# A change to a kernel

A Trainium2 kernel in Tile. Each change is traced through the code before it is run; then its result is given, and at the end why.

## The inputs

From the reference program:

~~~python
D_MODEL = 1024
BATCH = 1
SEQ = 256
DEPTH = 2
CHUNK = 64
Q_BLOCK = 128
EPS = 1e-6
ROPE_BASE = 10000.0
RET_HEADS = 4
RET_DK = 128
RET_DV = 256
RET_QK = RET_HEADS * RET_DK
RET_V = RET_HEADS * RET_DV
LRU_WIDTH = D_MODEL
LRU_BLOCKS = 8
LRU_BW = LRU_WIDTH // LRU_BLOCKS
CONV_W = 4
LRU_C = 8.0
FOX_HEADS = 8
FOX_DH = 128
FOX_W = FOX_HEADS * FOX_DH
D_FF = 4 * D_MODEL
N_BRANCH = 3
SPLITS = (RET_QK, RET_QK, RET_V, RET_V, LRU_WIDTH, LRU_WIDTH, FOX_W, FOX_W, FOX_W, FOX_HEADS, N_BRANCH * D_MODEL)
D_IN = 2 * RET_QK + 2 * RET_V + 2 * LRU_WIDTH + 3 * FOX_W + FOX_HEADS + N_BRANCH * D_MODEL
kernel_name = 'chunk_causal_hybrid_retention_rglru_fox_block'
_drawn_inputs = setup_inputs
def setup_inputs(seed: int = 0) -> dict:
    key = jax.random.key(seed)
    ks = jax.random.split(key, 28)
    f32 = jnp.float32
    L, D = DEPTH, D_MODEL
    def nrm(k, shape, scale):
        return jax.random.normal(k, shape, f32) * scale
    a0 = jax.random.uniform(ks[14], (L, LRU_WIDTH), f32, 0.9, 0.999)
    s = a0 ** (1.0 / LRU_C)
    lam = jnp.log(s) - jnp.log1p(-s)
    return {
        'x': nrm(ks[0], (BATCH, SEQ, D), 1.0),
        'c': nrm(ks[1], (BATCH, D), 1.0),
        'ada_w': nrm(ks[2], (L, D, 6 * D), D ** -0.5),
        'ada_b': nrm(ks[3], (L, 6 * D), 0.02),
        'norm_pre_mix': 1.0 + nrm(ks[4], (L, D), 0.05),
        'norm_post_mix': 1.0 + nrm(ks[5], (L, D), 0.05),
        'norm_pre_mlp': 1.0 + nrm(ks[6], (L, D), 0.05),
        'norm_post_mlp': 1.0 + nrm(ks[7], (L, D), 0.05),
        'w_in': nrm(ks[8], (L, D, D_IN), D ** -0.5),
        'conv_w': nrm(ks[9], (L, CONV_W, LRU_WIDTH), CONV_W ** -0.5),
        'conv_b': nrm(ks[10], (L, LRU_WIDTH), 0.02),
        'lru_w_a': nrm(ks[11], (L, LRU_BLOCKS, LRU_BW, LRU_BW), LRU_BW ** -0.5),
        'lru_b_a': nrm(ks[12], (L, LRU_WIDTH), 0.02),
        'lru_w_x': nrm(ks[13], (L, LRU_BLOCKS, LRU_BW, LRU_BW), LRU_BW ** -0.5),
        'lru_b_x': nrm(ks[15], (L, LRU_WIDTH), 0.02),
        'lru_lambda': lam,
        'fox_b_f': jax.random.uniform(ks[16], (L, FOX_HEADS), f32, 1.0, 5.0),
        'ret_w_o': nrm(ks[17], (L, RET_V, D), RET_V ** -0.5),
        'lru_w_o': nrm(ks[18], (L, LRU_WIDTH, D), LRU_WIDTH ** -0.5),
        'fox_w_o': nrm(ks[19], (L, FOX_W, D), FOX_W ** -0.5),
        'w_out': nrm(ks[20], (L, D, D), D ** -0.5),
        'mlp_w1': nrm(ks[21], (L, D, D_FF), D ** -0.5),
        'mlp_w2': nrm(ks[22], (L, D_FF, D), D_FF ** -0.5),
    }
def setup_inputs(seed=0):
    import zlib
    import numpy as np
    out = dict(_drawn_inputs(seed))
    spreads = {}
    factors = {'conv_b': 3.109, 'lru_b_a': 34.473, 'lru_b_x': 8.0}
    for name, (base, spread) in spreads.items():
        noise = np.random.default_rng([zlib.crc32(name.encode()), seed]).standard_normal(out[name].shape)
        drawn = base * np.exp(spread * noise) if base else spread * noise
        out[name] = jnp.asarray(drawn.astype(out[name].dtype))
    for name, factor in factors.items():
        out[name] = (out[name] * factor).astype(out[name].dtype)
    return out
~~~

## The kernel

This version passes the check below.

~~~python
import math
from contextlib import ExitStack
import numpy as np
import concourse.bass as bass
import concourse.tile as tile
from concourse import mybir
from concourse._compat import with_exitstack
F32 = mybir.dt.float32
F32R = mybir.dt.float32r
I32 = mybir.dt.int32
BF16 = mybir.dt.bfloat16
AF = mybir.ActivationFunctionType
ALU = mybir.AluOpType
PSUM = bass.MemoryType.PSUM
KH = 4
NRAW = 5
NHL = 4
PL = None
ROW_SLOTS = {('rv', 0): (PL, PL), ('qk', 0): (PL, PL), ('rv', 1): ('T1', 'T2'), ('qk', 1): ('T3', 'T4'),
             ('rv', 2): (PL, PL), ('qk', 2): (PL, PL), ('rv', 3): ('T8', 'T10'), ('qk', 3): ('T5', 'T9')}
SLOTS = {('lru', 0): ('T3', 'T4'),
         ('rv', 0): ('T2', PL), ('rv', 1): (PL, PL), ('rv', 2): (PL, 'T6'), ('rv', 3): ('T9', 'T10'),
         ('w_o', 0): ('T5', 'T6'), ('w_o', 3): ('T8', 'T9'),
         ('w1', 0): ('T10', PL), ('w1', 1): (PL, PL), ('w1', 2): (PL, 'T6'), ('w1', 3): ('T5', 'T8'),
         ('w2', 14): ('T6', 'T9'), ('w2', 15): ('T10', 'T1')}
TRN = 3
TRF = (0, 3)
PIN = True
DEEP = ('w1', 'w2', 'w_f')
SPARE_SLOTS = (PL, PL, PL, PL, 'T6', 'T9', 'T10')
P = 128
D = 1024
KD = D // P
S = 256
L = 2
FF = 4 * D
NH_R = 4
NH_F = 8
C = 256
EPS = 1e-6
QSCALE = 128 ** -0.5
GELU_C = math.sqrt(2.0 / math.pi)
PARTS = {'sh_m': 0, 'sc_m': 1, 'gt_m': 2, 'sh_f': 3, 'sc_f': 4, 'gt_f': 5}
W_IN = {'rq': (0, 512), 'rk': (512, 512), 'rv': (1024, 1024), 'rg': (2048, 1024), 'lx': (3072, 1024),
        'ly': (4096, 1024), 'fq': (5120, 1024), 'fk': (6144, 1024), 'fv': (7168, 1024),
        'g0': (8200, 1024), 'g1': (9224, 1024), 'g2': (10248, 1024)}
FF_OFF = 8192
VEC = {}
_o = 0
for _n, _w in (('ada_b', 48), ('pre_mix', 8), ('post_mix', 8), ('pre_mlp', 8), ('post_mlp', 8), ('conv_w', 32),
               ('conv_b', 8), ('b_a', 8), ('b_x', 8), ('lam', 8), ('b_f', 8)):
    VEC[_n] = (_o, _w)
    _o += _w
NVEC = _o
CON = {}
_o = 0
for _n, _w in (('ident', 128), ('cos', 256), ('sin', 256), ('dec', NH_R * 256), ('mask', 256), ('tri', 256)):
    CON[_n] = (_o, _w)
    _o += _w
NCON = _o
def mix_order(l):
    first = 'g0 g0 g0 lx g0 lx g1 lx g1 lx lru' if l == 0 else \
            'rv rv rv rv rq rk g0 rq rk g0 lx g0 lx g0 lx g1 lx lru g1'
    rest = 'rg rg rg rg g1 w_r w_r w_r w_r g1 ly ly ly ly fq w_l w_l w_l w_l fv fv fv fv fq fq fq fk fk fk fk g2 g2 g2 ' \
           'g2 w_f w_f w_f w_f w_o w_o w_o w_o'
    order = first.split() + rest.split()
    return [(n, order[:i].count(n)) for i, n in enumerate(order)]
def mlp_order():
    w1 = lambda g: [('w1', 4 * g + c) for c in range(4)]
    w2 = lambda g: [('w2', 4 * g + c) for c in range(4)]
    return w1(0) + w1(1) + w2(0) + w1(2) + w2(1) + w1(3) + w2(2) + w2(3)
def wide(name, cix):
    return name in ('rv', 'w_o', 'w2') or (name == 'w1' and cix < 4)
def weight_order():
    order = [o for c in range(4) for o in (('ada', 0, 'sc_m', c), ('ada', 0, 'sh_m', c), ('rows', 0, 'rv', c),
                                           ('rows', 0, 'qk', c))]
    def spread(l, gem, ada, lo, hi):
        at = [lo + (hi - lo) * i // max(len(ada), 1) for i in range(len(ada))]
        for i, (n, c) in enumerate(gem):
            order.append(('gemm', l, n, c))
            while at and at[0] <= i:
                at.pop(0)
                order.append(ada.pop(0))
        assert not ada
    for l in range(L):
        n = len(mix_order(l))
        spread(l, mix_order(l), [('ada', l, p, c) for p in ('gt_m', 'sc_f', 'sh_f') for c in range(4)], n - 25, n - 8)
        parts = [(l, 'gt_f')] + ([(l + 1, 'sc_m'), (l + 1, 'sh_m')] if l + 1 < L else [])
        spread(l, mlp_order(), [('ada',) + p + (c,) for p in parts for c in range(4)], 5, 25)
    return order
ORDER = weight_order()
@with_exitstack
def trunk_kernel(ctx, tc, x, c, vec, con, ffw, wts, out):
    nc = tc.nc
    cpool = ctx.enter_context(tc.tile_pool(name="cpool", bufs=1))
    wp = ctx.enter_context(tc.tile_pool(name="wp", bufs=2))
    up = ctx.enter_context(tc.tile_pool(name="up", bufs=1))
    tp = ctx.enter_context(tc.tile_pool(name="tp", bufs=2))
    sp = ctx.enter_context(tc.tile_pool(name="sp", bufs=2))
    pg = ctx.enter_context(tc.tile_pool(name="pg", bufs=2, space=PSUM))
    pa = ctx.enter_context(tc.tile_pool(name="pa", bufs=4, space=PSUM))
    dp = ctx.enter_context(tc.tile_pool(name="dp", bufs=2, space=bass.MemoryType.DRAM))
    pz = ctx.enter_context(tc.tile_pool(name="pz", bufs=2, space=PSUM))
    V, A, T = nc.vector, nc.scalar, nc.tensor
    csb = cpool.tile([P, NCON], F32, name="csb")
    vsb = cpool.tile([P, L, NVEC], F32, name="vsb")
    sir = cpool.tile([P, D], F32, name="sir")
    xs = cpool.tile([P, 2, D], F32, name="xs")
    ccol = sp.tile([P, KD], F32, name="ccol")
    nc.sync.dma_start(ccol, c)
    nc.sync.dma_start(csb[:, :P], con[:, :P])
    for t in range(2):
        nc.sync.dma_start(xs[:, t, :], x[t])
    nc.sync.dma_start(vsb, vec)
    def cn(name):
        o, w = CON[name]
        return csb[:, o:o + w]
    def vc(l, name):
        o, w = VEC[name]
        return vsb[:, l, o:o + w]
    ident = cn('ident')
    ones = cpool.tile([P, P], F32, name="ones")
    V.memset(ones, 1.0)
    col1 = cpool.tile([P, 1], F32, name="col1")
    V.memset(col1, 1.0)
    mhalf = cpool.tile([P, 8], F32, name="mhalf")
    V.memset(mhalf, -0.5)
    lf = cpool.tile([P, 2, P], F32, name="lf")
    V.memset(lf, 0.0)
    NPT = 2
    pth = [cpool.tile([P, 512], F32R, name=f"pth{i}") for i in range(NPT)]
    ptl = [cpool.tile([P, 512], F32R, name=f"ptl{i}") for i in range(NPT)]
    sel = cpool.tile([P, NH_F, P], F32R, name="sel")
    def log1p(e, n):
        d = sp.tile([P, 16], F32, name="lp_d", tag="lp_d")[:, :n]
        z = sp.tile([P, 16], F32, name="lp_z", tag="lp_z")[:, :n]
        w = sp.tile([P, 16], F32, name="lp_w", tag="lp_w")[:, :n]
        p = sp.tile([P, 16], F32, name="lp_p", tag="lp_p")[:, :n]
        V.tensor_scalar(d, e, 2.0, None, ALU.add)
        V.reciprocal(d, d)
        V.tensor_tensor(z, e, d, ALU.mult)
        V.tensor_tensor(w, z, z, ALU.mult)
        V.tensor_scalar(p, w, 1.0 / 15, None, ALU.mult)
        for k in (13, 11, 9, 7, 5, 3):
            V.scalar_tensor_tensor(p, p, 1.0 / k, w, ALU.add, ALU.mult)
        V.scalar_tensor_tensor(p, p, 1.0, z, ALU.add, ALU.mult)
        return p
    def rstd(total, n, scale, eng=nc.gpsimd):
        v = sp.tile([P, 8], F32, name="rs_v", tag="rs_v")[:, :n]
        r = sp.tile([P, 8], F32, name="rs_r", tag="rs_r", bufs=4)[:, :n]
        eng.tensor_scalar(v, total, scale, EPS, ALU.mult, ALU.add)
        nc.gpsimd.tensor_tensor(r, v, mhalf[:, :n], ALU.pow)
        return r
    def sumsq(ms, sq, first, last):
        nc.gpsimd.tensor_tensor(sq[:, 0, :], sq[:, 0, :], sq[:, 1, :], ALU.add)
        for j in range(2):
            T.matmul(ms[:, j:j + 1], sq[:, 0, j * P:(j + 1) * P], col1, start=(first and j == 0),
                     stop=(last and j == 1), skip_group_check=True)
    pos = [0]
    def raw_half(i, extra=None):
        n = C if extra is None else C + NH_F
        t = wp.tile([P, KH, n], F32, name="wraw", tag="wraw", bufs=NRAW)
        src = wts[pos[0], i]
        if extra is None:
            nc.sync.dma_start(t.rearrange("p k c -> p (k c)"), src)
        else:
            nc.sync.dma_start(t[:, :, :C], src.rearrange("p (k c) -> p k c", k=KH))
            nc.sync.dma_start(t[:, :, C:], extra[:, i * KH:(i + 1) * KH, :])
        return t
    spare = [0]
    def load_split(l, name, cix, rows=False, between=None):
        parts = []
        for i in range(2):
            t = raw_half(i, ffw[l] if (name, cix) == ('fv', 0) else None)
            n = t.shape[-1]
            if rows:
                own = ROW_SLOTS[name, cix][i]
            elif (name, cix) in SLOTS:
                own = SLOTS[name, cix][i]
            elif name in ('w1', 'w2') and (name, cix) < ('w2', 12):
                own = SPARE_SLOTS[spare[0] % len(SPARE_SLOTS)]
                spare[0] += 1
            else:
                own = PL
            if own:
                both = U(own, [P, 2, KH, C], F32R, "wown")
                hi, lo = both[:, 0], both[:, 1]
            else:
                hi = wp.tile([P, KH, n], F32R, name="whi", tag="whi", bufs=NHL)
                lo = wp.tile([P, KH, n], F32R, name="wlo", tag="wlo", bufs=NHL)
            A.copy(hi, t)
            if between and i == 0:
                between()
            V.tensor_tensor(lo, t, hi.bitcast(F32), ALU.subtract)
            parts.append((hi, lo))
        pos[0] += 1
        if rows:
            return [[p.rearrange("p (k j) c -> p k (j c)", k=2) for p in hl] for hl in parts]
        if wide(name, cix):
            parts = [[p.rearrange("p (k j) c -> p k (j c)", k=2) for p in hl] for hl in parts]
            return [(parts[k // 2][0][:, k % 2, :], parts[k // 2][1][:, k % 2, :]) for k in range(KH)]
        return [(parts[k // KH][0][:, k % KH, :], parts[k // KH][1][:, k % KH, :]) for k in range(KD)]
    mods = {l: cpool.tile([P, 48], F32, name=f"mod{l}") for l in range(L)}
    def silu_rows():
        th = sp.tile([P, KD], F32, name="cth")
        A.activation(th, ccol, AF.Tanh, scale=0.5)
        V.scalar_tensor_tensor(th, th, 1.0, ccol, ALU.add, ALU.mult)
        for j, copy in ((0, A.copy), (1, V.tensor_copy)):
            ps = pa.tile([P, 4, P], F32, name="crp", tag="a")
            for k in range(4):
                T.transpose(ps[:, k, :], th[:, 4 * j + k:4 * j + k + 1].to_broadcast([P, P]), ident)
            copy(sir[:, j * 512:(j + 1) * 512], ps.rearrange("p k c -> p (k c)"))
    def mod_bias(l, o, n, src):
        V.tensor_tensor(mods[l][:, o:o + n], src, vc(l, 'ada_b')[:, o:o + n], ALU.add)
    def ada_step(l, part, cix):
        m = sp.tile([P, 2], F32, name="mcol")
        for j in range(2):
            t = raw_half(j).rearrange("p k c -> p (k c)")
            V.scalar_tensor_tensor(t, t, 0.5, sir, ALU.mult, ALU.mult, accum_out=m[:, j:j + 1])
        pos[0] += 1
        mod_bias(l, PARTS[part] * 8 + 2 * cix, 2, m)
    ahead = []
    def prefetch(n=2):
        while len(ahead) < n and pos[0] < len(ORDER):
            o = ORDER[pos[0]]
            if o[0] == 'gemm':
                ahead.append((o[1:], load_split(*o[1:])))
            else:
                ada_step(*o[1:])
    def weight(l, name, cix):
        prefetch(3 if name in DEEP else 2)
        key, w = ahead.pop(0)
        assert key == (l, name, cix), (key, l, name, cix)
        return w
    sides = []
    BAR = object()
    class Side:
        def __init__(self, gen, *after):
            self.gen, self.after, self.done = gen, after, False
            sides.append(self)
        def step(self):
            if any(not a.done for a in self.after):
                return BAR
            c = next(self.gen, None)
            if c is None:
                self.done = True
                sides.remove(self)
                return 0.0
            return c
    def side(budget=None):
        if budget is None:
            while sides:
                sides[0].step()
            return
        i = 0
        while budget > 0 and i < len(sides):
            n, c = len(sides), sides[i].step()
            if c is BAR:
                i += 1
            elif len(sides) == n:
                budget -= c
    def finish(s):
        while not s.done:
            for x in sides[:sides.index(s) + 1]:
                x.step()
    def mod(l, part):
        return mods[l][:, PARTS[part] * 8:PARTS[part] * 8 + 8]
    def mm3(ps, ah, al, bh, bl, start, stop, **kw):
        T.matmul(ps, ah, bh, start=start, stop=False, **kw)
        T.matmul(ps, ah, bl, start=False, stop=False, **kw)
        T.matmul(ps, al, bh, start=False, stop=stop, **kw)
    def gemm(w, xh, xl, ps=None, start=True, stop=True):
        if ps is None:
            ps = pg.tile([P, 2, S], F32, name="ps", tag="g")
        for k in range(KD):
            for m in range(2):
                ms = slice(m * P, (m + 1) * P)
                mm3(ps[:, m, :], w[k][0][:, ms], w[k][1][:, ms], xh[:, k, :], xl[:, k, :],
                    start and k == 0 and m == 0, stop and k == KD - 1 and m == 1, skip_group_check=True)
        return ps
    def gemm_n(w, xh, xl, ps=None):
        if ps is None:
            ps = pg.tile([P, 2, C], F32, name="ps", tag="g")
        for k in range(KD):
            for t in range(2):
                tk = slice(t * P, (t + 1) * P)
                own = type(ps) is list
                mm3(ps[t] if own else ps[:, t, :], xh[:, k, tk], xl[:, k, tk], w[k][0], w[k][1],
                    k == 0 and (own or t == 0), k == KD - 1 and (own or t == 1), skip_group_check=True)
        return ps
    def gemm_wide(i, w, xh, xl, ps, t, start, stop):
        tk = slice(t * P, (t + 1) * P)
        for k in range(KH):
            kx = KH * (i // 2) + k
            mm3(ps, xh[:, kx, tk], xl[:, kx, tk], w[k][0], w[k][1], start and kx == 0, stop and kx == KD - 1)
    def quad_banks(*pools):
        return [[pool.tile([P, 512], F32, name="ps", tag=tag) for j in range(2)] for pool, tag in pools]
    def last_quad(ws, xh, xl, nm, banks, start):
        for t in range(2):
            for i in range(4):
                if (t, i) == (1, 3):
                    nm.transposes(0)
                gemm_wide(i, ws[i], xh, xl, banks[t][i % 2], t, start, True)
            for j in range(2):
                nm.chunk(banks[t][j], j, t)
            nm.finish(t)
    def first_quad(l, name, nm, evac):
        ws = [weight(l, name, i) for i in range(4)]
        banks = quad_banks((pg, "g"), (pa, "a"))
        for t in range(2):
            for i in range(4):
                if (t, i) == (0, 3):
                    nm.transposes(1)
                gemm_wide(i, ws[i], *nm.h, banks[t][i % 2], t, True, True)
            for j in range(2):
                evac(banks[t][j], t, j)
    def U(tag, shape, dt, name):
        return up.tile(shape, dt, name=name, tag=tag)
    def tmp(tag, name, dt=F32, shape=(P, 2, S), **kw):
        return tp.tile(list(shape), dt, name=name, tag=tag, **kw)
    def pre_scale(l, sub, a):
        V.scalar_tensor_tensor(a, mod(l, 'sc_' + sub), 1.0, vc(l, 'pre_mix' if sub == 'm' else 'pre_mlp'),
                               ALU.add, ALU.mult)
    def new_h():
        return (U("hh", [P, KD, S], F32R, "hh"), U("hl", [P, KD, S], F32R, "hl"))
    def square_sum(x, acc):
        j = tp.tile([P, D], BF16, name="junk", tag="t0")[:, :x.shape[-1]]
        A.activation(j, x, AF.Square, accum_out=acc)
    def transposed(x, k0, out, pin=False):
        pt = pz.tile([P, 4, P], F32, name="xT", tag="z")
        for k in range(4):
            i = T.transpose(pt[:, k, :], x[:, (k0 + k) * P:(k0 + k + 1) * P], ident)
            if pin and k == 0:
                tc.keep_in_program_order(i)
        out(pt, k0)
    def first_rows():
        silu_rows()
        xn = U("T6", [P, 2, D], F32, "xn")
        xr = U("T7", [P, KD, S], F32, "xr")
        def norm(t):
            ss = sp.tile([P, 1], F32, name="ss1")
            square_sum(xs[:, t, :], ss)
            r = rstd(ss, 1, 1.0 / D)
            V.tensor_scalar(xn[:, t, :], xs[:, t, :], r, None, ALU.mult)
            for k0 in (0, 4):
                transposed(xn[:, t, :], k0, lambda pt, k0: A.copy(xr[:, k0:k0 + 4, t * P:(t + 1) * P], pt))
        a = sp.tile([P, KD], F32, name="a0")
        hh, hl = new_h()
        for s in range(4):
            for t, part in enumerate(('sc_m', 'sh_m')):
                if s == 0:
                    norm(t)
                ada_step(0, part, s)
            ks = slice(2 * s, 2 * s + 2)
            sh = mod(0, 'sh_m')
            def rows():
                V.scalar_tensor_tensor(a[:, ks], mod(0, 'sc_m')[:, ks], 1.0, vc(0, 'pre_mix')[:, ks], ALU.add,
                                       ALU.mult)
                for k in (2 * s, 2 * s + 1):
                    f = tmp("t1", "hf")
                    A.activation(hh[:, k, :], xr[:, k, :], AF.Identity, bias=sh[:, k:k + 1], scale=a[:, k:k + 1])
                    V.tensor_scalar(f[:, 0, :], xr[:, k, :], a[:, k:k + 1], sh[:, k:k + 1], ALU.mult, ALU.add)
                    V.tensor_tensor(hl[:, k, :], f[:, 0, :], hh[:, k, :].bitcast(F32), ALU.subtract)
            w = load_split(0, 'rv', s, True, rows)
            if s == 0:
                rv = [[pool.tile([P, 2, C], F32, name="rvp", tag=tag) for pool, tag in ((pg, "g"), (pz, "z"))]
                      for t in range(2)]
                qk = [[pa.tile([P, 2, S], F32, name="qkp", tag="a") for i in range(2)] for j in range(2)]
            for j in range(2):
                for t in range(2):
                    tk = slice(t * P, (t + 1) * P)
                    for kk in range(2):
                        k = 2 * s + kk
                        mm3(rv[t][j].rearrange("p h c -> p (h c)"), hh[:, k, tk], hl[:, k, tk], w[j][0][:, kk, :],
                            w[j][1][:, kk, :], k == 0, k == KD - 1)
            w = load_split(0, 'qk', s, True)
            if s == 3:
                nc.sync.dma_start(csb[:, P:5 * P], con[:, P:5 * P])
                prefetch(1)
                nc.sync.dma_start(csb[:, 5 * P:], con[:, 5 * P:])
            for j in range(2):
                for i in range(2):
                    for kk in range(2):
                        k = 2 * s + kk
                        for m in range(2):
                            cs = slice((2 * i + m) * P, (2 * i + m + 1) * P)
                            mm3(qk[j][i][:, m, :], w[j][0][:, kk, cs], w[j][1][:, kk, cs], hh[:, k, :], hl[:, k, :],
                                k == 0 and m == 0, k == KD - 1 and m == 1, skip_group_check=True)
        return (hh, hl), rv, qk
    class Norms:
        def __init__(self, l, sub, nxt, tags):
            self.nxt = nxt
            n = 24 if nxt else 8
            cols = sp.tile([P, 24], F32, name="rcols")
            V.tensor_tensor(cols[:, 0:8], mod(l, 'gt_' + sub), vc(l, 'post_mix' if sub == 'm' else 'post_mlp'),
                            ALU.mult)
            if nxt:
                pre_scale(*nxt, cols[:, 8:16])
                V.tensor_copy(cols[:, 16:24], mod(nxt[0], 'sh_' + nxt[1]))
            pt = pz.tile([24, P], F32, name="rT", tag="z")
            T.transpose(pt[:n, :], cols[:, :n], ident)
            row = sp.tile([24, P], F32, name="rrow", bufs=1)
            A.copy(row[:n], pt[:n])
            d = dp.tile([24, P], F32, name="drow")
            nc.sync.dma_start(d[:n], row[:n])
            r1 = U(tags[0], [P, 2, D], F32, "rows1")
            self.g = r1[:, 0, :]
            def spread(dst, i):
                src = d[8 * i:8 * i + 8].rearrange("a b -> (a b)")[None, :].to_broadcast([P, D])
                nc.sync.dma_start(dst, src)
            spread(self.g, 0)
            if nxt:
                r2 = U(tags[1], [P, 2, D], F32, "rows2")
                self.a, self.sh = r1[:, 1, :], r2[:, 0, :]
                spread(self.a, 1)
                spread(self.sh, 2)
                self.tmp = r2[:, 1, :]
            self.y = U(tags[2], [P, 2, D], F32, "y")
            self.ss = sp.tile([P, 2, 2], F32, name="ss")
            self.h = None
        def chunk(self, ps, i, t):
            cs = slice(i * 2 * C, (i + 1) * 2 * C)
            square_sum(ps, self.ss[:, t, i:i + 1])
            if i == 1:
                s1 = sp.tile([P, 1], F32, name="s1")
                nc.gpsimd.tensor_tensor(s1, self.ss[:, t, 0:1], self.ss[:, t, 1:2], ALU.add)
                self.r = rstd(s1, 1, 1.0 / D)
            V.tensor_tensor(self.y[:, t, cs], ps, self.g[:, cs], ALU.mult)
        def finish(self, t):
            xt = xs[:, t, :]
            for cs in (slice(0, 512), slice(512, D)):
                V.scalar_tensor_tensor(xt[:, cs], self.y[:, t, cs], self.r, xt[:, cs], ALU.mult, ALU.add)
                if not self.nxt:
                    nc.sync.dma_start(out[t][:, cs], xt[:, cs])
            if not self.nxt:
                return
            if self.h is None:
                self.h = new_h()
            hh, hl = self.h
            s2 = sp.tile([P, 1], F32, name="s2")
            square_sum(xt, s2)
            V.tensor_tensor(self.tmp, xt, self.a, ALU.mult)
            r = rstd(s2, 1, 1.0 / D)
            for cs in (slice(0, 512), slice(512, D)):
                f = self.tmp[:, cs]
                V.scalar_tensor_tensor(f, f, r, self.sh[:, cs], ALU.mult, ALU.add)
        def transposes(self, t):
            if not self.nxt:
                return
            hh, hl = self.h
            tk = slice(t * P, (t + 1) * P)
            def put(pt, k0):
                ks = slice(k0, k0 + 4)
                A.copy(hh[:, ks, tk], pt)
                V.tensor_tensor(hl[:, ks, tk], pt, hh[:, ks, tk].bitcast(F32), ALU.subtract)
            for k0 in (0, 4):
                transposed(self.tmp, k0, put, PIN)
    sp2 = cpool.tile([P, L, 8], F32, name="sp2")
    sp4 = cpool.tile([P, L, 8], F32, name="sp4")
    hba = cpool.tile([P, L, 8], F32, name="hba")
    hbx = cpool.tile([P, L, 8], F32, name="hbx")
    def late_consts():
        pin = tc.keep_in_program_order
        for t in pth + ptl:
            pin(A.copy(t[:, 0:P], lf[:, 0, :]))
        for i in range(NH_F):
            pin(A.mul(sel[:, i, :], ident[:, i:i + 1].to_broadcast([P, P]), -1.0))
        lam = vsb[:, :, VEC['lam'][0]:VEC['lam'][0] + 8]
        e = sp.tile([P, L, 8], F32, name="lam_e")
        pin(A.activation(e, lam, AF.Abs))
        A.activation(e, e, AF.Exp, scale=-1.0)
        p = log1p(e.rearrange("p l k -> p (l k)"), 16).rearrange("p (l k) -> p l k", l=L)
        n = sp.tile([P, L, 8], F32, name="lam_n")
        pin(V.tensor_scalar(n, lam, -1.0, 0.0, ALU.mult, ALU.max))
        V.scalar_tensor_tensor(n, p, 2.0, n, ALU.mult, ALU.add)
        V.tensor_scalar(sp2, n, 2.0, None, ALU.mult)
        V.tensor_scalar(sp4, n, -4.0, None, ALU.mult)
        pin(V.tensor_scalar(hba, vsb[:, :, VEC['b_a'][0]:VEC['b_a'][0] + 8], 0.5, None, ALU.mult))
        pin(V.tensor_scalar(hbx, vsb[:, :, VEC['b_x'][0]:VEC['b_x'][0] + 8], 0.5, None, ALU.mult))
    ptc = [0]
    def next_pt():
        i = ptc[0] % NPT
        ptc[0] += 1
        return pth[i], ptl[i]
    LONG = ('lx', 'ly')
    BUDGET = {'lx': 0.6, 'rq': 0.8, 'rk': 0.8, 'rv': 1.6, 'g0': 3.0, 'rg': 1.4, 'w_r': 2.4, 'ly': 0.8, 'g1': 3.0,
              'w_l': 1.7, 'fq': 2.4, 'fv': 2.4, 'fk': 2.4, 'g2': 3.0, 'w_f': 1.2, 'w_o': 1.0}
    def mixer(l, nm, h=None, rvp=None, qkp=None):
        hh, hl = h or nm.h
        def G(name, i, x=None, natural=False):
            side(BUDGET[name])
            w = weight(l, name, i)
            ps = pa.tile([P, 2, S], F32, name="ps", tag="a") if name in LONG else None
            return (gemm_n if natural else gemm)(w, *(x or (hh, hl)), ps)
        def pair(i):
            return slice(2 * i, 2 * i + 2)
        def lo(out, x, hi):
            V.tensor_tensor(out, x, hi.bitcast(F32), ALU.subtract)
        u = U("T6", [P, KD, S], F32, "lru_u")
        ta = U("T7", [P, KD, S], F32, "lru_t")
        aa = U("T8", [P, KD, S], F32, "lru_a")
        wc = vc(l, 'conv_w').rearrange("p (i k) -> p i k", i=4)
        wl = []
        def lru_gates(i):
            ks = pair(i)
            uh = tmp("uh", "uh", F32R, bufs=1)
            ul = tmp("ul", "ul", F32R, bufs=1)
            A.copy(uh, u[:, ks, :])
            lo(ul, u[:, ks, :], uh)
            yield 0.6
            yield BAR
            pss = []
            for g in range(2):
                ps = pa.tile([P, 2, S], F32, name="lg", tag="a")
                pss.append(ps)
                for m in range(2):
                    k = 2 * i + m
                    cs = slice(g * P, (g + 1) * P)
                    mm3(ps[:, m, :], wl[0][k][0][:, cs], wl[0][k][1][:, cs], uh[:, m, :], ul[:, m, :], True, True)
            ti = tmp("t1", "ti")
            for m in range(2):
                k = 2 * i + m
                A.activation(aa[:, k, :], pss[0][:, m, :], AF.Tanh, bias=hba[:, l, k:k + 1], scale=0.5)
                A.activation(ti[:, m, :], pss[1][:, m, :], AF.Tanh, bias=hbx[:, l, k:k + 1], scale=0.5)
                A.activation(ta[:, k, :], aa[:, k, :], AF.Tanh, bias=sp2[:, l, k:k + 1], scale=sp2[:, l, k:k + 1])
                A.activation(aa[:, k, :], aa[:, k, :], AF.Exp, bias=sp4[:, l, k:k + 1], scale=sp4[:, l, k:k + 1])
            V.scalar_tensor_tensor(u[:, ks, :], ti, 1.0, u[:, ks, :], ALU.add, ALU.mult)
            yield 0.6
            V.scalar_tensor_tensor(aa[:, ks, :], aa[:, ks, :], 1.0, ta[:, ks, :], ALU.add, ALU.mult)
            yield 0.6
            V.tensor_scalar(aa[:, ks, :], aa[:, ks, :], -1.0, 1.0, ALU.mult, ALU.add)
            V.tensor_scalar(ta[:, ks, :], ta[:, ks, :], 0.0, None, ALU.max)
            yield 0.7
        def recurrence():
            tc.keep_in_program_order(A.activation(ta, ta, AF.Sqrt, scale=1.0 / 16))
            yield 0.0
            for i in range(4):
                ks = pair(i)
                V.scalar_tensor_tensor(ta[:, ks, :], aa[:, ks, :], 1.0, ta[:, ks, :], ALU.add, ALU.mult)
                yield 0.6
                V.tensor_tensor(u[:, ks, :], u[:, ks, :], ta[:, ks, :], ALU.mult)
                yield 0.6
                for m in (2 * i, 2 * i + 1):
                    V.tensor_tensor_scan(u[:, m, :], aa[:, m, :], u[:, m, :], 0.0, ALU.mult, ALU.add)
                    yield 0.6
        qk = {}
        vh = U("T3", [P, 2, D], F32R, "rvh")
        vl = U("T4", [P, 2, D], F32R, "rvl")
        dec = cn('dec').rearrange("p (h q) -> p h q", h=NH_R)
        ret = {}
        def ret_head(h):
            if h == 0:
                ret['o'] = U("T5", [P, NH_R, 2, S], F32, "ro_o")
                ret['ms'] = pz.tile([P, 2 * NH_R], F32, name="msr", tag="z")
            ps = pa.tile([P, 512], F32, name="rs", tag="a")
            for kb, off in ((1, 0), (0, S)):
                rq, rk = qk['rq'], qk['rk']
                mm3(ps[:, off:off + S], rk[:, 0, h, kb * P:(kb + 1) * P], rk[:, 1, h, kb * P:(kb + 1) * P],
                    rq[:, 0, h, :], rq[:, 1, h, :], True, True)
            pr = tmp("t2", "pr", shape=(P, 384))
            V.tensor_tensor(pr[:, 0:P], ps[:, P:S], dec[:, h, 0:P], ALU.mult)
            V.tensor_tensor(pr[:, P:384], ps[:, S:512], dec[:, h, :], ALU.mult)
            ph, pl = next_pt()
            A.copy(ph[:, P:512], pr)
            lo(pl[:, P:512], pr, ph[:, P:512])
            yield 1.1
            yield BAR
            po = pa.tile([P, 2, S], F32, name="ropv", tag="a")
            for d in range(2):
                cs = slice(h * 256 + d * P, h * 256 + (d + 1) * P)
                for kb, off in ((0, S), (1, 0)):
                    mm3(po[:, d, :], vh[:, kb, cs], vl[:, kb, cs], ph[:, off:off + S], pl[:, off:off + S], kb == 0,
                        kb == 1)
            sq = tmp("t0", "sq")
            A.activation(sq, po, AF.Square)
            A.copy(ret['o'][:, h], po)
            yield BAR
            sumsq(ret['ms'][:, 2 * h:2 * h + 2], sq, h == 0, h == NH_R - 1)
            yield 0.0
        def ret_norm():
            o = ret['o']
            rr = rstd(ret['ms'], 2 * NH_R, 1.0 / 256, V)
            V.tensor_scalar(rr, rr, 0.5, None, ALU.mult)
            yield BAR
            for g in range(2):
                R = pa.tile([P, 2, S], F32, name="Rr", tag="a")
                for i in range(4):
                    T.transpose(R[:, i // 2, (i % 2) * P:(i % 2 + 1) * P],
                                rr[:, 4 * g + i:4 * g + i + 1].to_broadcast([P, P]), ident)
                for m in range(2):
                    h = 2 * g + m
                    V.tensor_tensor(o[:, h], o[:, h], R[:, m, None, :].to_broadcast([P, 2, S]), ALU.mult)
                yield 1.2
        cum = []
        def forget(z):
            e = sp.tile([P, 2, NH_F], F32, name="ffe")
            V.tensor_tensor(z, z, vc(l, 'b_f')[:, None, :].to_broadcast([P, 2, NH_F]), ALU.add)
            A.activation(e, z, AF.Abs)
            A.activation(e, e, AF.Exp, scale=-1.0)
            yield 0.2
            yield BAR
            p1 = log1p(e.rearrange("p t h -> p (t h)"), 16).rearrange("p (t h) -> p t h", t=2)
            V.tensor_scalar(z, z, 0.0, None, ALU.min)
            V.scalar_tensor_tensor(lf[:, :, 0:NH_F], p1, -2.0, z, ALU.mult, ALU.add)
            yield 1.5
            for _ in range(4):
                yield BAR
            pc = pz.tile([P, S], F32, name="pc", tag="z")
            T.matmul(pc, lf[:, 0, :], cn('tri'), start=True, stop=False, skip_group_check=True)
            T.matmul(pc[:, P:], lf[:, 1, :], cn('tri')[:, :P], start=False, stop=True, skip_group_check=True)
            ch = tmp("ch", "ch", F32R, (P, S), bufs=1)
            cl = tmp("cl", "cl", F32R, (P, S), bufs=1)
            A.copy(ch, pc)
            lo(cl, pc, ch)
            cum.extend((ch, cl))
            yield 0.4
        def rv_evac(ps, h, t):
            mu = sp.tile([P, 2], F32, name="mu", bufs=4)
            V.tensor_reduce(mu, ps, mybir.AxisListType.X, ALU.add)
            V.tensor_scalar(mu, mu, -1.0 / 256, None, ALU.mult)
            for i in range(2):
                cs = slice(h[i] * C, (h[i] + 1) * C)
                A.activation(vh[:, t[i], cs], ps[:, i, :], AF.Identity, bias=mu[:, i:i + 1])
                V.scalar_tensor_tensor(vl[:, t[i], cs], ps[:, i, :], mu[:, i:i + 1], vh[:, t[i], cs].bitcast(F32),
                                       ALU.add, ALU.subtract)
        if rvp:
            for j in range(2):
                for t in range(2):
                    rv_evac(rvp[t][j], (2 * j, 2 * j + 1), (t, t))
        else:
            first_quad(l, 'rv', nm, lambda ps, t, j: rv_evac(ps.rearrange("p (h c) -> p h c", h=2), (2 * j, 2 * j + 1),
                                                             (t, t)))
        qk.update(rq=U("T1", [P, 2, NH_R, S], F32R, "rq"), rk=U("T2", [P, 2, NH_R, S], F32R, "rk"))
        heads = []
        def rope(name, i, ps):
            t = qk[name]
            sw = tmp("t1", "sw")
            A.copy(sw[0:64], ps[64:128])
            A.copy(sw[64:128], ps[0:64])
            r = tmp("t2", "ro")
            V.tensor_tensor(r, ps, cn('cos')[:, None, :].to_broadcast([P, 2, S]), ALU.mult)
            V.tensor_tensor(sw, sw, cn('sin')[:, None, :].to_broadcast([P, 2, S]), ALU.mult)
            yield 1.2
            V.tensor_tensor(r, r, sw, ALU.add)
            A.copy(t[:, 0, pair(i), :], r)
            lo(t[:, 1, pair(i), :], r, t[:, 0, pair(i), :])
            yield 1.2
        def add_heads(i, *after):
            heads.extend(Side(ret_head(h), *after, *heads[h - NPT:h - NPT + 1]) for h in (2 * i, 2 * i + 1))
            if i == 1:
                heads.append(Side(ret_norm(), *heads))
        gate = {}
        def gate_evac(b, i):
            if i == 0:
                gate[b] = U("T9" if b else "T10", [P, KD, S], F32, "gate")
            A.activation(gate[b][:, pair(i), :], G(f'g{b}', i), AF.Tanh, scale=0.5)
        def merge(b, wname, i, y):
            ps = G(wname, i, y)
            ks = pair(i)
            mg = gate[0][:, ks, :]
            if b == 0:
                V.scalar_tensor_tensor(mg, mg, 1.0, ps, ALU.add, ALU.mult)
                return
            t = tmp("t1", "mt")
            V.scalar_tensor_tensor(t, gate[b][:, ks, :], 1.0, ps, ALU.add, ALU.mult)
            V.tensor_tensor(mg, mg, t, ALU.add)
        def conv(i):
            ps = G('lx', i)
            for m in range(2):
                k = 2 * i + m
                A.activation(u[:, k, :], ps[:, m, :], AF.Identity, bias=vc(l, 'conv_b')[:, k:k + 1],
                             scale=wc[:, 3, k:k + 1])
            for s in (1, 2, 3):
                for m in range(2):
                    k = 2 * i + m
                    V.scalar_tensor_tensor(u[:, k, s:], ps[:, m, :S - s], wc[:, 3 - s, k:k + 1], u[:, k, s:],
                                           ALU.mult, ALU.add)
        def ret_gate(i, y):
            ps = G('rg', i)
            th = tmp("t1", "th")
            A.activation(th, ps, AF.Tanh, scale=0.5)
            V.scalar_tensor_tensor(th, th, 1.0, ps, ALU.add, ALU.mult)
            V.tensor_tensor(th, th, ret['o'][:, i], ALU.mult)
            A.copy(y[0][:, pair(i), :], th)
            lo(y[1][:, pair(i), :], th, y[0][:, pair(i), :])
        def gelu_gate(i, y):
            ps = G('ly', i)
            g = tmp("t1", "ge")
            A.activation(g, ps, AF.Square, scale=math.sqrt(0.044715))
            V.scalar_tensor_tensor(g, g, 1.0, ps, ALU.add, ALU.mult)
            A.activation(g, g, AF.Tanh, scale=GELU_C)
            V.scalar_tensor_tensor(g, g, 1.0, ps, ALU.add, ALU.mult)
            V.tensor_tensor(g, g, u[:, pair(i), :], ALU.mult)
            A.copy(y[0][:, pair(i), :], g)
            lo(y[1][:, pair(i), :], g, y[0][:, pair(i), :])
        def fox_q(i, qh, ql):
            ps = G('fq', i)
            A.mul(qh[:, pair(i), :], ps, QSCALE)
            V.scalar_tensor_tensor(ql[:, pair(i), :], ps, QSCALE, qh[:, pair(i), :].bitcast(F32), ALU.mult,
                                   ALU.subtract)
        def fox_v(i, vh, vl):
            cs = slice(i * C, (i + 1) * C)
            if i:
                ps = G('fv', i, natural=True)
                A.copy(vh[:, :, cs], ps)
                lo(vl[:, :, cs], ps, vh[:, :, cs])
                return
            side(BUDGET['fv'])
            pf = [pa.tile([P, C + NH_F], F32, name="pf", tag="a") for t in range(2)]
            gemm_n(weight(l, 'fv', 0), hh, hl, pf)
            z = sp.tile([P, 2, NH_F], F32, name="ffz")
            for t in range(2):
                A.copy(vh[:, t, cs], pf[t][:, :C])
                lo(vl[:, t, cs], pf[t][:, :C], vh[:, t, cs])
                V.tensor_copy(z[:, t, :], pf[t][:, C:])
            Side(forget(z))
        def fox_k(i, kh, kl):
            ps = G('fk', i)
            A.copy(kh[:, pair(i), :], ps)
            lo(kl[:, pair(i), :], ps, kh[:, pair(i), :])
            Side(fox(i))
        mk = cn('mask')
        def fox(i):
            ss, sms = [], []
            for m in range(2):
                h = 2 * i + m
                ps = pa.tile([P, 2, S], F32, name="fs", tag="a")
                for qb in range(2):
                    qs = slice(qb * P, (qb + 1) * P)
                    T.matmul(ps[:, qb, :], sel[:, h, :], cum[0], start=True, stop=False)
                    T.matmul(ps[:, qb, :], sel[:, h, :], cum[1], start=False, stop=False)
                    mm3(ps[:, qb, :], fq[0][:, h, qs], fq[1][:, h, qs], fk[0][:, h, :], fk[1][:, h, :], False, True)
                s = tmp("t2", "sm", shape=(P, 384))
                mx = sp.tile([P, 2], F32, name="mx")
                sm = sp.tile([P, 2], F32, name="sm_")
                ss.append(s)
                sms.append(sm)
                V.tensor_tensor_reduce(out=s[:, 0:P], in0=ps[:, 0, 0:P], in1=mk[:, P:S], scale=1.0, scalar=-3e38,
                                       op0=ALU.add, op1=ALU.max, accum_out=mx[:, 0:1])
                V.tensor_tensor_reduce(out=s[:, P:384], in0=ps[:, 1, :], in1=mk, scale=1.0, scalar=-3e38,
                                       op0=ALU.add, op1=ALU.max, accum_out=mx[:, 1:2])
                V.tensor_scalar(mx, mx, -1.0, None, ALU.mult)
                A.activation(s[:, 0:P], s[:, 0:P], AF.Exp, bias=mx[:, 0:1], accum_out=sm[:, 0:1])
                A.activation(s[:, P:384], s[:, P:384], AF.Exp, bias=mx[:, 1:2], accum_out=sm[:, 1:2])
                yield 0.7
            for s, sm in zip(ss, sms):
                V.reciprocal(sm, sm)
                V.tensor_scalar(s[:, 0:P], s[:, 0:P], sm[:, 0:1], None, ALU.mult)
                V.tensor_scalar(s[:, P:384], s[:, P:384], sm[:, 1:2], None, ALU.mult)
            yield 1.0
            yield BAR
            pts = []
            for s in ss:
                pt = pa.tile([P, 512], F32, name="ft", tag="a")
                T.transpose(pt[:, P:2 * P], s[:, 2 * P:3 * P], ident)
                T.transpose(pt[:, 2 * P:3 * P], s[:, 0:P], ident)
                T.transpose(pt[:, 3 * P:4 * P], s[:, P:2 * P], ident)
                ph, pl = next_pt()
                pts.append((ph, pl))
                A.copy(ph[:, P:512], pt[:, P:512])
                lo(pl[:, P:512], pt[:, P:512], ph[:, P:512])
                yield 0.5
            yield BAR
            po = pa.tile([P, 2, S], F32, name="fo", tag="a")
            for m in range(2):
                h = 2 * i + m
                ph, pl = pts[m]
                cs = slice(h * P, (h + 1) * P)
                for kb, off in ((0, S), (1, 0)):
                    mm3(po[:, m, :], fv[0][:, kb, cs], fv[1][:, kb, cs], ph[:, off:off + S], pl[:, off:off + S], kb == 0,
                        kb == 1)
            A.copy(yf[0][:, pair(i), :], po)
            lo(yf[1][:, pair(i), :], po, yf[0][:, pair(i), :])
            yield 0.6
        if qkp:
            for i in range(2):
                add_heads(i, *[Side(rope(n, i, qkp[j][i])) for j, n in enumerate(('rq', 'rk'))])
            late_consts()
        for n, i in mix_order(l):
            if n in ('rq', 'rk'):
                for _ in rope(n, i, G(n, i)):
                    pass
                if n == 'rk':
                    add_heads(i)
            elif n in ('g0', 'g1', 'g2'):
                gate_evac(int(n[1]), i)
            elif n == 'lx':
                conv(i)
            elif n == 'lru':
                for h in heads[:NH_R]:
                    finish(h)
                wl.append(weight(l, 'lru', 0))
                gs = [Side(lru_gates(j)) for j in range(4)]
            elif n == 'rg':
                if i == 0:
                    finish(heads[-1])
                    yr = U("T1", [P, KD, S], F32R, "yrh"), U("T2", [P, KD, S], F32R, "yrl")
                ret_gate(i, yr)
            elif n == 'w_r':
                if i == 0:
                    rec = Side(recurrence(), *gs)
                merge(0, 'w_r', i, yr)
            elif n == 'ly':
                if i == 0:
                    finish(rec)
                    yl = U("T3", [P, KD, S], F32R, "ylh"), U("T4", [P, KD, S], F32R, "yll")
                gelu_gate(i, yl)
            elif n == 'w_l':
                merge(1, 'w_l', i, yl)
            elif n == 'fq':
                if i == 0:
                    fq = U("T1", [P, NH_F, S], F32R, "fqh"), U("T2", [P, NH_F, S], F32R, "fql")
                fox_q(i, *fq)
            elif n == 'fv':
                if i == 0:
                    fv = U("T3", [P, 2, D], F32R, "fvh"), U("T4", [P, 2, D], F32R, "fvl")
                fox_v(i, *fv)
            elif n == 'fk':
                if i == 0:
                    fk = U("T5", [P, NH_F, S], F32R, "fkh"), U("T6", [P, NH_F, S], F32R, "fkl")
                    yf = U("T7", [P, KD, S], F32R, "yfh"), U("T8", [P, KD, S], F32R, "yfl")
                fox_k(i, *fk)
            elif n == 'w_f':
                if i == 0:
                    side()
                    mh, ml = U("T1", [P, KD, S], F32R, "mh"), U("T2", [P, KD, S], F32R, "ml")
                    nm = Norms(l, 'm', (l, 'f'), ("T3", "T4", "T7"))
                merge(2, 'w_f', i, yf)
                ks = pair(i)
                A.mul(mh[:, ks, :], gate[0][:, ks, :], 0.5)
                V.scalar_tensor_tensor(ml[:, ks, :], gate[0][:, ks, :], 0.5, mh[:, ks, :].bitcast(F32), ALU.mult,
                                       ALU.subtract)
        ws = [weight(l, 'w_o', i) for i in range(4)]
        last_quad(ws, mh, ml, nm, quad_banks((pa, "a"), (pa, "a")), True)
        return nm
    def mlp(l, nm):
        hh, hl = nm.h
        nxt = (l + 1, 'm') if l + 1 < L else None
        hid = {}
        def new_hid(g):
            ta, tb = (("T1", "T2"), ("T3", "T4"))[g % 2]
            hid[g] = (U(ta, [P, KD, S], F32R, "mih"), U(tb, [P, KD, S], F32R, "mil"))
        def keep(g, ks, tk, f):
            hi, lo = hid[g][0][:, ks, tk], hid[g][1][:, ks, tk]
            A.copy(hi, f)
            V.tensor_tensor(lo, f, hi.bitcast(F32), ALU.subtract)
        def act(ps):
            r = tmp("t1", "mr", shape=ps.shape)
            A.activation(r, ps, AF.Relu)
            f = tmp("t2", "mf", shape=ps.shape)
            V.tensor_tensor(f, r, r, ALU.mult)
            return f
        new_hid(0)
        def first_act(ps, t, j):
            f = act(ps)
            pt = pa.tile([P, 4, P], F32, name="hT", tag="a")
            for m in range(4):
                T.transpose(pt[:, m, :], f[:, m * P:(m + 1) * P], ident)
            keep(0, slice(4 * j, 4 * j + 4), slice(t * P, (t + 1) * P), pt)
        first_quad(l, 'w1', nm, first_act)
        banks = quad_banks((pa, "a"), (pa, "a"))
        for name, i in mlp_order()[4:28]:
            w = weight(l, name, i)
            g, cix = divmod(i, 4)
            if name == 'w1':
                if cix == 0:
                    new_hid(g)
                keep(g, slice(2 * cix, 2 * cix + 2), slice(0, S), act(gemm(w, hh, hl)))
                continue
            for t in range(2):
                gemm_wide(cix, w, *hid[g], banks[t][cix % 2], t, g == 0, False)
        nm = Norms(l, 'f', nxt, ("T7", "T8", "T5"))
        last_quad([weight(l, 'w2', 12 + i) for i in range(4)], *hid[3], nm, banks, False)
        return nm
    nm = None
    for l in range(L):
        nm = mlp(l, mixer(l, nm) if l else mixer(l, None, *first_rows()))
    assert pos[0] == len(ORDER)
def constants():
    f32 = np.float32
    inv = (f32(10000.0) ** (-np.arange(64, dtype=f32) / f32(64))).astype(f32)
    ang = (np.arange(S, dtype=f32)[None, :] * inv[:, None]).astype(f32)
    cs, sn = np.cos(ang.astype(np.float64)), np.sin(ang.astype(np.float64))
    con = np.zeros((P, NCON), np.float64)
    def put(name, a):
        o, w = CON[name]
        con[:, o:o + w] = a
    put('ident', np.eye(P))
    put('cos', np.concatenate([cs, cs]))
    put('sin', np.concatenate([-sn, sn]))
    k = np.arange(P)[:, None]
    q = np.arange(S)[None, :]
    dec = []
    for h in range(NH_R):
        g = 1.0 - 2.0 ** (-5.0 - h)
        d = np.where(k // 64 <= q // 64, g ** np.abs(q - k), 0.0) * QSCALE
        dec.append(d)
    put('dec', np.concatenate(dec, 1))
    put('mask', np.where(q - P <= k, 0.0, -1e30))
    put('tri', np.where(k <= q, 1.0, 0.0))
    return con.astype(f32)
def layout(inputs):
    a = {n: np.asarray(v) for n, v in inputs.items()}
    f32 = np.float32
    def cols(v):
        return v.reshape(-1, P).T
    x = np.ascontiguousarray(a['x'].reshape(2, P, D))
    c = np.ascontiguousarray(a['c'].reshape(KD, P).T)
    vec = np.zeros((P, L, NVEC), f32)
    names = {'ada_b': 'ada_b', 'pre_mix': 'norm_pre_mix', 'post_mix': 'norm_post_mix', 'pre_mlp': 'norm_pre_mlp',
             'post_mlp': 'norm_post_mlp', 'conv_w': 'conv_w', 'conv_b': 'conv_b', 'b_a': 'lru_b_a', 'b_x': 'lru_b_x',
             'lam': 'lru_lambda'}
    for l in range(L):
        for n, src in names.items():
            o, w = VEC[n]
            vec[:, l, o:o + w] = cols(a[src][l].reshape(-1))
        o, w = VEC['b_f']
        vec[:, l, o:o + w] = a['fox_b_f'][l][None, :]
    ffw = np.ascontiguousarray(a['w_in'][:, :, FF_OFF:FF_OFF + NH_F].reshape(L, KD, P, NH_F).transpose(0, 2, 1, 3))
    wts = np.empty((len(ORDER), 2, P, KH * C), f32)
    for i, o in enumerate(ORDER):
        l = o[1]
        if o[0] == 'rows':
            s = W_IN['rv' if o[2] == 'rv' else 'rq'][0]
            w = a['w_in'][l][o[3] * C:(o[3] + 1) * C, s:s + D]
            wts[i] = w.reshape(2, P, 2, 512).transpose(2, 1, 0, 3).reshape(2, P, KH * C)
            continue
        if o[0] == 'ada':
            s = PARTS[o[2]] * D + o[3] * C
            w = a['ada_w'][l][:, s:s + C]
            wts[i] = w.T.reshape(2, P, D)
            continue
        n, j = o[2], o[3]
        if n == 'lru':
            w = np.concatenate([a['lru_w_a'][l], a['lru_w_x'][l]], 2).reshape(D, C)
        elif n in W_IN:
            w = a['w_in'][l][:, W_IN[n][0]:W_IN[n][0] + W_IN[n][1]]
        elif n == 'w1':
            w = a['mlp_w1'][l]
        elif n == 'w2':
            w, j = a['mlp_w2'][l][j // 4 * D:(j // 4 + 1) * D], j % 4
        else:
            w = a[{'w_r': 'ret_w_o', 'w_l': 'lru_w_o', 'w_f': 'fox_w_o', 'w_o': 'w_out'}[n]][l]
        if wide(n, j):
            w = w[j // 2 * 512:(j // 2 + 1) * 512, j % 2 * 512:(j % 2 + 1) * 512]
            wts[i] = w.reshape(2, 2, P, 512).transpose(0, 2, 1, 3).reshape(2, P, KH * C)
        else:
            w = w if n == 'lru' else w[:, j * C:(j + 1) * C]
            wts[i] = w.reshape(2, KH, P, C).transpose(0, 2, 1, 3).reshape(2, P, KH * C)
    return {'x': x, 'c': c, 'vec': vec, 'con': constants(), 'ffw': ffw, 'wts': wts}
def kernel(**inputs):
    import concourse.bacc as bacc
    from concourse.bass_utils import run_bass_kernel_spmd
    nc = bacc.Bacc("TRN2", target_bir_lowering=False, num_devices=1)
    arrays, args = {}, []
    for name, a in layout(inputs).items():
        arrays[f"in_{name}_dram"] = a
        args.append(nc.dram_tensor(f"in_{name}_dram", a.shape, mybir.dt.from_np(a.dtype), kind="ExternalInput").ap())
    args.append(nc.dram_tensor("out_0_dram", (2, P, D), F32, kind="ExternalOutput").ap())
    with tile.TileContext(nc) as tc:
        trunk_kernel(tc, *args)
    r = run_bass_kernel_spmd(nc, [arrays], core_ids=[0])
    o = r.results[0]["out_0_dram"]
    return np.asarray(o).reshape(1, S, D)
~~~

## The check

Each version is built for the chip and then run in the instruction-level simulator with its race detector on. The run must end, and the outputs must be finite and agree with the reference within bounds. A version can fail by a data race, a semaphore race, a deadlock, NaN or inf, wrong values, a read of memory that it has not written, or a refusal by the build. The simulator fills memory that was never written with NaN and refuses most reads of bytes that still belong to an earlier tile. Tile gives a tile its slot at its first write; tiles of one tag take their slots in the order in which the code first writes them, while other ready work may be reordered; a deadlock over slots is found when the kernel is built.

## Change 1, to the kernel above

~~~diff
--- before.py
+++ after.py
@@ -71,6 +71,8 @@
     return w1(0) + w1(1) + w2(0) + w1(2) + w2(1) + w1(3) + w2(2) + w2(3)
 def wide(name, cix):
     return name in ('rv', 'w_o', 'w2') or (name == 'w1' and cix < 4)
+MIXR = ((25, 8), (22, 8))
+MLPR = ((5, 28), (5, 15))
 def weight_order():
     order = [o for c in range(4) for o in (('ada', 0, 'sc_m', c), ('ada', 0, 'sh_m', c), ('rows', 0, 'rv', c),
                                            ('rows', 0, 'qk', c))]
@@ -84,9 +86,10 @@
         assert not ada
     for l in range(L):
         n = len(mix_order(l))
-        spread(l, mix_order(l), [('ada', l, p, c) for p in ('gt_m', 'sc_f', 'sh_f') for c in range(4)], n - 25, n - 8)
-        parts = [(l, 'gt_f')] + ([(l + 1, 'sc_m'), (l + 1, 'sh_m')] if l + 1 < L else [])
-        spread(l, mlp_order(), [('ada',) + p + (c,) for p in parts for c in range(4)], 5, 25)
+        parts = [(l, p) for p in ('gt_m', 'sc_f', 'sh_f')][l:]
+        spread(l, mix_order(l), [('ada',) + p + (c,) for p in parts for c in range(4)], *(n - i for i in MIXR[l]))
+        parts = [(l, 'gt_f')] + [(i, p) for i in range(l + 1, L) for p in ('sc_m', 'sh_m', 'gt_m')]
+        spread(l, mlp_order(), [('ada',) + p + (c,) for p in parts for c in range(4)], *MLPR[l])
     return order
 ORDER = weight_order()
 @with_exitstack
~~~

### Trace

1. The diff, hunk by hunk.
   - New module constants `MIXR` and `MLPR`, read only in `weight_order`.
   - Mixer spread: `parts` is sliced by `[l:]`, and the window becomes `n - MIXR[l][0]` to `n - MIXR[l][1]`.
   - MLP spread: `gt_m` of the next layer joins the list, and the windows become (5, 28) and (5, 15).
   - Touched: `ORDER`, hence `wts`, `pos`, the `wraw` rotation (`NRAW = 5`), `mcol`, and when columns of `mods[l]` are written.

2. Does the list still hold each chunk once? Row prologue: `sc_m`, `sh_m` of layer 0, 8 entries. Mixer 0: `[0:]` keeps three parts, 12. MLP 0: `gt_f` of 0 and `sc_m`, `sh_m`, `gt_m` of 1, 16. Mixer 1: `[1:]` leaves `sc_f`, `sh_f`, 8. MLP 1: `range(2, 2)` is empty, so `gt_f`, 4. The total is 48 = 2 layers x 6 parts x 4, as before (8+12+12+12+4). The tuples have the form `('ada', l, part, c)`, which `ada_step(*o[1:])` takes. `layout` walks the same `ORDER`, so host rows and `wts[pos[0], i]` stay paired.

3. Can `assert not ada` trip? Mixer 0: n = 11+42 = 53, window 28 to 45, unchanged. MLP 0: `5 + 23*i//16` gives 5, 6, 7, 9, 10, 12, 13, 15, 16, 17, 19, 20, 22, 23, 25, 26. Mixer 1: n = 19+42 = 61, window 39 to 53, giving 39, 40, 42, 44, 46, 47, 49, 51. MLP 1: 5, 7, 10, 12. Each is below its list length (53, 32, 61, 32), so every entry is placed.

4. Is every `mods` column written before its read in code order? A read traced first would meet unwritten columns.
   - `Norms(0, 'f', (1, 'm'))` is built after the loop over `mlp_order()[4:28]`. It reads `gt_f` of 0 and `sc_m`, `sh_m` of 1, which are entries 0 to 11, the last after gemm 20. `weight` at index 27 calls `prefetch(3)`, which has carried the cursor through gemm 29, past all 16 entries (last after gemm 26). Closed.
   - `Norms(1, 'm', (1, 'f'))` is built at `w_f` 0, index 53, before its `weight` call. The last call was `g2` 3, index 52, with `prefetch(2)`, which loads through index 53. The last `sh_f` chunk sits after index 51, so it is traced before 52 is loaded. Closed by one gemm of margin plus the prefetch.
   - The `gt_m` of layer 1 it also reads was written in MLP 0, entries 12 to 15. Columns 16 to 23 of `mods[1]` belong to `PARTS['gt_m'] = 2` alone, in a `cpool` tile that lives throughout, so nothing overwrites them in between.
   - `Norms(1, 'f', None)` reads only `gt_f`, entries after 5, 7, 10 and 12. Closed.

5. Do moved `ada_step` calls have their inputs? `V.scalar_tensor_tensor(t, t, 0.5, sir, ...)` reads `sir`, filled by `silu_rows` at the start, and `vc(1, 'ada_b')` comes from the one `vsb` load. Operands are F32 in SBUF on VectorE, with the same shapes. `mcol` is consumed at once by `mod_bias`.

6. Can the `wraw` ring close a cycle? An ada entry takes two of five slots, and each is freed by the VectorE instruction that reads it; that instruction waits on its load, `sir`, and an `mcol` slot freed by an earlier `mod_bias`. None of these waits on a later weight. A gemm load ahead of it may hold two slots while `A.copy(hi, t)` waits for an own slot such as `T6` or a `whi` slot. Those waits depend on gemm order, `SLOTS` and the `spare` count, which ada entries do not advance. `ahead` also counts gemms only, so the distance of each gemm load is unchanged. Two ada entries never stand between the same two gemms in the new positions, so bursts do not grow.

7. Is a new race possible? Tile tracks the write of `mods[1]` and its later reads on one tile and generates the semaphores. The moved instructions use neither PSUM nor a manual wait. The VectorE accumulator (`accum_out`) lies inside one instruction, so a neighbour cannot split it.

8. SBUF growth is nil: no tile was added or resized, and `wts` keeps `len(ORDER)`.

9. Weighing: the riskiest access is the read of `sh_f` of layer 1 in `Norms(1, 'm', ...)`, closed by entry 51 being executed in the prefetch ahead of gemm 52. The early `gt_m` write is closed by its disjoint columns. What remains is the slot schedule under a shifted DMA order, where no cycle was found. The forecast is a pass.

Verdict before the run: it passes the check (chance of passing: 93 in 100).

### Result

The version passed the check.

## Why change 1 passed

A near version read memory that it had not written, or went out of bounds:

~~~text
RuntimeError: Attempt to read data for sbuf tensor mod0_104 (id: 20) accessed memory that's partially uninitialized
~~~

From that version to this one:

~~~diff
--- before.py
+++ after.py
@@ -72,4 +72,6 @@
 def wide(name, cix):
     return name in ('rv', 'w_o', 'w2') or (name == 'w1' and cix < 4)
+MIXR = ((25, 8), (22, 8))
+MLPR = ((5, 28), (5, 15))
 def weight_order():
     order = [o for c in range(4) for o in (('ada', 0, 'sc_m', c), ('ada', 0, 'sh_m', c), ('rows', 0, 'rv', c),
@@ -85,7 +87,8 @@
     for l in range(L):
         n = len(mix_order(l))
-        spread(l, mix_order(l), [('ada', l, p, c) for p in ('gt_m', 'sc_f', 'sh_f') for c in range(4)], n - 22, n - 5)
-        parts = [(l, 'gt_f')] + ([(l + 1, 'sc_m'), (l + 1, 'sh_m')] if l + 1 < L else [])
-        spread(l, mlp_order(), [('ada',) + p + (c,) for p in parts for c in range(4)], 5, 25)
+        parts = [(l, p) for p in ('gt_m', 'sc_f', 'sh_f')][l:]
+        spread(l, mix_order(l), [('ada',) + p + (c,) for p in parts for c in range(4)], *(n - i for i in MIXR[l]))
+        parts = [(l, 'gt_f')] + [(i, p) for i in range(l + 1, L) for p in ('sc_m', 'sh_m', 'gt_m')]
+        spread(l, mlp_order(), [('ada',) + p + (c,) for p in parts for c in range(4)], *MLPR[l])
     return order
 ORDER = weight_order()
~~~

The most fragile point is the build of `Norms(l, 'm', (l, 'f'), ...)` at `w_f` 0, before that `w_f`'s own `weight` call. It reads all of `sh_f` through `V.tensor_copy(cols[:, 16:24], mod(nxt[0], 'sh_' + nxt[1]))`. The code sets the rule: the last call before it, `g2` 3, stops prefetching once the gemm of `w_f` 0 is loaded, so an ada entry must stand after `g2` 3 or earlier.

`MIXR = ((25, 8), (22, 8))` keeps that. In mixer 0, `g2` 3 is index 44 and the last entry follows index 43. In mixer 1, `g2` 3 is index 52 and the last entry follows 51. Each has one gemm of margin. The `gt_m` of layer 1, moved into MLP 0, ends after index 26, while prefetch in that loop reaches 29.

The near version used `n - 22, n - 5`. In mixer 0 that is 31 to 48, and its last two entries follow 45 and 46. They are `sh_f` chunks 2 and 3, so columns 28 to 31 of `mods[0]` were unwritten at the build. The message names `mod0_104` as partially uninitialized; the reader is likely that `tensor_copy`. The upper offset of 8 in place of 5 is what prevents it.

On a chip. No chip run of this version is shown, and a pass in the simulator leaves that open.

The trace in hindsight. The forecast was right. Step 4 decided it: for `Norms(0, 'f', (1, 'm'))` and `Norms(1, 'm', (1, 'f'))` it compared the last ada entry with the gemm up to which prefetch had run when each is built. No step that the verdict rests on is false. Step 7's aside that `accum_out` lies inside one instruction is not what the Trainium skill states on its page "VectorE: DVE Perf Modes": there an op that also writes out its accumulator counts as two instructions, the main one and an accumulator read. The change leaves that call as it was. The recounted positions hold: 5 to 26 in MLP 0, 39 to 51 in mixer 1, and 48 chunks in all. Step 4 left out the mixer 0 build, the place where the near version likely failed; step 3 only notes its window as unchanged, 28 to 45, which puts the last entry after 43. The pass settles step 6's open doubt, that the shifted load order might close a cycle over the slots, for this build. No step rested on left-out lines.

To carry over. When work that fills a buffer is rescheduled in a prefetched list, compute the last entry's position for every consumer and compare it with how far prefetch has run when that consumer is traced, including consumers traced before their own `weight` call.
